# A change to a kernel

A Trainium2 kernel in raw Bass. Each change is traced through the code before it is run; then its result is given, and at the end why.

## The inputs

From the reference program:

~~~python
D_MODEL = 1024
BATCH = 1
SEQ = 512
DEPTH = 1
SB_HEADS = 8
SB_HEAD_DIM = 64
SB_WIDTH = SB_HEADS * SB_HEAD_DIM
SB_BLOCK = 128
GDN_HEADS = 4
GDN_HEAD_DIM = 128
GDN_WIDTH = GDN_HEADS * GDN_HEAD_DIM
GDN_CONV = 4
GDN_CHUNK = 64
D_MIX = SB_WIDTH + GDN_WIDTH
D_IN = 3 * SB_WIDTH + 4 * GDN_WIDTH + 2 * GDN_HEADS
PEER_HEADS = 8
PEER_NKEYS = 128
PEER_EXPERTS = PEER_NKEYS * PEER_NKEYS
PEER_DKEY = 256
PEER_HALF = PEER_DKEY // 2
PEER_TOPK = 16
PEER_TOKEN_BLOCK = 128
EPS = 1e-6
kernel_name = 'hybrid_stickbreak_gdn_peer'
_drawn_inputs = setup_inputs
def setup_inputs(seed: int = 0) -> dict:
    key = jax.random.key(seed)
    ks = jax.random.split(key, 17)
    f32 = jnp.float32
    L = DEPTH
    def nrm(k, shape, scale):
        return jax.random.normal(k, shape, f32) * scale
    def gain(k, shape):
        return 1.0 + 0.02 * jax.random.normal(k, shape, f32)
    dt = jnp.exp(jax.random.uniform(ks[8], (L, GDN_HEADS), f32, math.log(1e-3), math.log(1e-1)))
    return {
        'x': jax.random.normal(ks[0], (BATCH, SEQ, D_MODEL), f32),
        'norm1_g': gain(ks[1], (L, D_MODEL)),
        'w_in': nrm(ks[2], (L, D_MODEL, D_IN), D_MODEL ** -0.5),
        'sb_q_norm_g': gain(ks[3], (L, SB_HEAD_DIM)),
        'sb_k_norm_g': gain(ks[4], (L, SB_HEAD_DIM)),
        'sb_out_norm_g': gain(ks[5], (L, SB_HEAD_DIM)),
        'gdn_conv_w': nrm(ks[6], (L, GDN_CONV, 3 * GDN_WIDTH), GDN_CONV ** -0.5),
        'gdn_a_log': jnp.log(jax.random.uniform(ks[7], (L, GDN_HEADS), f32, 1.0, 16.0)),
        'gdn_dt_bias': dt + jnp.log(-jnp.expm1(-dt)),
        'gdn_out_norm_g': gain(ks[9], (L, GDN_HEAD_DIM)),
        'w_out': nrm(ks[10], (L, D_MIX, D_MODEL), D_MIX ** -0.5),
        'norm2_g': gain(ks[11], (L, D_MODEL)),
        'peer_w_q': nrm(ks[12], (L, D_MODEL, PEER_HEADS * PEER_DKEY), D_MODEL ** -0.5),
        'peer_keys1': nrm(ks[13], (L, PEER_HEADS, PEER_NKEYS, PEER_HALF), PEER_HALF ** -0.5),
        'peer_keys2': nrm(ks[14], (L, PEER_HEADS, PEER_NKEYS, PEER_HALF), PEER_HALF ** -0.5),
        'peer_u': nrm(ks[15], (L, PEER_EXPERTS, D_MODEL), D_MODEL ** -0.5),
        'peer_v': nrm(ks[16], (L, PEER_EXPERTS, D_MODEL), PEER_TOPK ** -0.5),
    }
def setup_inputs(seed=0):
    import zlib
    import numpy as np
    out = dict(_drawn_inputs(seed))
    spreads = {}
    factors = {'sb_q_norm_g': 5.552,
     'sb_k_norm_g': 6.448,
     'sb_out_norm_g': 3.399,
     'gdn_out_norm_g': 15.256,
     'norm2_g': 13.034}
    for name, (base, spread) in spreads.items():
        noise = np.random.default_rng([zlib.crc32(name.encode()), seed]).standard_normal(out[name].shape)
        drawn = base * np.exp(spread * noise) if base else spread * noise
        out[name] = __import__('jax').numpy.asarray(drawn.astype(out[name].dtype))
    for name, factor in factors.items():
        out[name] = (out[name] * factor).astype(out[name].dtype)
    return out
~~~

## The kernel

This version passes the check below. Parts that the changes do not touch are left out, as marked.

~~~python
import math
from contextlib import ExitStack
import concourse.bass as bass
from concourse import mybir
ALU = mybir.AluOpType
ACT = mybir.ActivationFunctionType
AX = mybir.AxisListType
F32 = mybir.dt.float32
I32 = mybir.dt.int32
U32 = mybir.dt.uint32
P = 128
D = 1024
T = 512
NT = T // P
DC = D // P
SBH, SBD = 8, 64
SBW = SBH * SBD
GH, GD = 4, 128
GW = GH * GD
CONV = 4
EPS = 1e-6
COL_GQ, COL_Z = 3 * SBW, 3 * SBW + 3 * GW
COL_AB = COL_Z + GW
PH, NKEYS, HALF, TOPK = 8, 128, 128, 16
KEY_BITS = 7
NS = 2 * PH
SEL = PH * TOPK
NEG = -1.0e30
LOWEST = -3.0e38
NL = 7
KB = 256
GT = 2
NG = NT // GT
TG = GT * P
BLOCK_COL = {"gq": COL_GQ, "gk": COL_GQ + GW, "gv": COL_GQ + 2 * GW, "z": COL_Z,
             "sq": 0, "sk": SBW, "sv": 2 * SBW}
CHANNELS = ("gq", "gk", "gv")
BLOCKS = [["gk", "gq", "gv", "z", "sk", "sq", "sv"], ["sk", "sq", "sv", "gk", "gq", "gv", "z"]]
WCOLS = 256
NBLK = 2 * len(BLOCKS[0])
NUNIT = 2 * NBLK
WRING = [3, 2]
AT_ONCE = [4, 2, 1, 1]
def step_heads(t, i):
    n = AT_ONCE[t]
    return [i % 2 + 2 * (hh + n * (i // 2)) for hh in range(n)]
UH = 2
UK = UH * TOPK
NQ = P // UK
LAG = UK + 4
UNITS = NT * PH // UH
ZG, ZW = 36, 32
CHOOSE_AT, CHOOSE_EVERY = SEL - 20, 14
LINKS = 13
def link_places():
    at = {}
    first = {(i, h): (i - 1) * SEL + CHOOSE_AT + CHOOSE_EVERY * h for i in range(1, NT) for h in range(PH)}
    first.update({(0, h): 24 + CHOOSE_EVERY * (h - 3) for h in range(3, PH)})
    first[0, 2] = 9
    for choice, n in first.items():
        for link in range(LINKS):
            at.setdefault(n + link, []).append(choice + (link,))
    for link in range(LINKS):
        at.setdefault(1 + link // 2, []).append((0, 1, link))
    return at
LINK_AT = link_places()
CHOICES = [(0, 0)] + sorted({choice[:2] for links in LINK_AT.values() for choice in links})
SOFT_BEFORE = 8
WEIGH_BEFORE, WEIGH_AFTER = [UK - 4, UK - 3, UK - 2], [1, 2, 3]
PAIRS = 9 * UK
QUAD = 4
QUADS = (NT * SEL - PAIRS) // QUAD
QUAD_ROWS = 9
SINGLE = NT * SEL - QUAD
HEAD_SOFT = 6
SOFT = {UK * (k + 1) - SOFT_BEFORE: k for k in range(PAIRS // UK)}
def consumed():
    count, out = 0, {}
    for n in range(NT * SEL + LAG):
        k, j = divmod(n - LAG, UK)
        if 0 <= k < PAIRS // UK and j % NQ == NQ - 1:
            for jj in range(j - NQ + 1, j + 1):
                count += 1
                out["v", k * UK + jj] = count
        q = (n - QUAD_ROWS - PAIRS) // QUAD
        if (n - QUAD_ROWS) % QUAD == 0 and 0 <= q < QUADS:
            for j in range(QUAD):
                count += 1
                out["pair", PAIRS + QUAD * q + j] = count
    return out
CONSUMED = consumed()
PAIR_KB = [130 + 8 * a for a in range(9)] + [48 + 8 * a for a in range(4)] + [16 + 8 * a for a in range(4)] + [203]
def pair_slots():
    free = {}
    for a in range(5):
        free[13 + a] = max(CONSUMED["v", n] for n in range(PAIRS) if n % 10 in (2 * a, 2 * a + 1))
    out, turns = {}, [0] * len(PAIR_KB)
    for n in range(PAIRS, NT * SEL):
        p = n - PAIRS
        slot = p if p < 13 else min(free, key=free.get)
        turns[slot] += 1
        out[n] = slot, turns[slot], free.get(slot, 0)
        free[slot] = CONSUMED["pair", n]
    return out
PAIR_AT = pair_slots()
def spread(main, extra):
    out, j = [], 0
    for i, m in enumerate(main):
        out.append(m)
        want = len(extra) * (i + 1) // len(main)
        out += extra[j:want]
        j = want
    return out
def unit(g, u):
    b, k = divmod(u, 2)
    return BLOCKS[g][b // 2], b % 2, k
def unit_of(g, name, part, k):
    return 4 * BLOCKS[g].index(name) + 2 * part + k
def inverse(t):
    return [("bc", t, 0), ("kk", t, 0)] + [(kind, t, lv) for lv in range(NL) for kind in ("x", "y")]
def recur(t):
    return [("nw", t, 0), ("vn", t, 0), ("os", t, 0), ("st", t, 0), ("on", t, 0)]
def stick(tiles, ahead):
    steps = [(t, i) for t in tiles for i in range(SBH // AT_ONCE[t])]
    out = []
    for k in range(len(steps) + ahead + 1):
        for kind, behind in (("z", 0), ("r", ahead), ("o", ahead + 1), ("sp", 1)):
            if 0 <= k - behind < len(steps):
                out.append((kind,) + steps[k - behind])
    return out
STICKS = [step[1:] for tiles in ([0, 1], [2, 3]) for step in stick(tiles, 2) if step[0] == "z"]
def route(t):
    return [("h2T", t, 0), ("h2T", t, 1), ("q", t, 0), ("q", t, 1), ("s", t, 0), ("q", t, 2), ("s", t, 1),
            ("q", t, 3), ("s", t, 2), ("s", t, 3)]
def first_group():
    after = {0: [("ga", 0, 0)], 1: [("silu", 0, 0), ("ga", 0, 1)], 4: [("silu", 0, 3), ("sqr", 0, 0)],
             5: [("ss", 0, 0), ("silu", 0, 4), ("ga", 0, 2)], 8: [("silu", 0, 7), ("sqr", 0, 1)],
             9: [("ss", 0, 1), ("silu", 0, 8)],
             10: [("silu", 0, 9), ("qk", 0, 0), ("qk", 1, 0)], 13: [("mv", 0, 0)], 14: [("mv", 1, 0), ("mk", 0, 0)],
             15: [("mk", 1, 0)], 18: [("sn", 0, 1)], 19: [("sn", 1, 1)], 20: [("sback", 0, 1)],
             21: [("sback", 1, 1)], 22: [("sn", 0, 0)], 23: [("sn", 1, 0)], 24: [("sback", 0, 0)], 25: [("sback", 1, 0)]}
    head, late = [], []
    for u in range(NUNIT):
        at = head if u <= 5 else late
        at.append(("proj", 0, u))
        at += after[u] if u in after else [("silu", 0, u - 1)] if 1 <= u <= 12 else []
    chains = []
    for a, b in zip(inverse(0), inverse(1)):
        chains += [a, b]
    out = [("xsq", 0, 0), ("xsc", 0, 0)] + [("ht", 0, i) for i in range(DC)] + head + spread(late, chains)
    out += [("z", 0, 0), ("z", 0, 1), ("nw", 0, 0), ("sp", 0, 0), ("r", 0, 0), ("vn", 0, 0), ("sp", 0, 1), ("r", 0, 1),
            ("o", 0, 0), ("os", 0, 0), ("o", 0, 1), ("osn", 0, 0), ("on", 0, 0), ("nw", 1, 0), ("st", 0, 0),
            ("z", 1, 0), ("z", 1, 1), ("sp", 1, 0), ("sp", 1, 1), ("mix", 0, 0), ("mix", 0, 1), ("r", 1, 0),
            ("wo", 0, 0), ("add", 0, 0), ("wo", 0, 1), ("add", 0, 1), ("n2", 0, 0), ("vn", 1, 0), ("z", 1, 2),
            ("os", 1, 0), ("st", 1, 0), ("h2T", 0, 0), ("h2T", 0, 1), ("r", 1, 1), ("sp", 1, 2), ("z", 1, 3), ("q", 0, 0),
            ("sp", 1, 3), ("s", 0, 0), ("choose", 0, 0), ("o", 1, 0), ("o", 1, 1), ("r", 1, 2), ("o", 1, 2),
            ("r", 1, 3), ("o", 1, 3), ("osn", 1, 0), ("on", 1, 0)]
    out += [("q", 0, 1), ("s", 0, 1), ("mix", 1, 0), ("mix", 1, 1), ("wo", 1, 0), ("wo", 1, 1), ("add", 1, 0), ("add", 1, 1),
            ("n2", 1, 0), ("xsq", 1, 0), ("q", 0, 2), ("s", 0, 2)]
    return out + [("h2T", 1, 0), ("h2T", 1, 1), ("q", 1, 0), ("s", 1, 0), ("q", 1, 1), ("s", 1, 1)]
HELD = {("st", 1, 0): 1, ("add", 1, 0): 8, ("add", 1, 1): 8, ("n2", 1, 0): 8}
LAST_QUERIES = {26: ("q", 0, 3), 27: ("s", 0, 3), 28: ("q", 1, 2), 29: ("s", 1, 2), 30: ("q", 1, 3), 31: ("s", 1, 3)}
def second_group():
    out = [("ht", 1, i) for i in range(DC)]
    norms = {5: [("sn", 2, 1)], 7: [("sback", 2, 1)], 8: [("sback", 3, 1)], 9: [("sn", 2, 0)],
             11: [("sback", 2, 0), ("sback", 3, 0)]}
    for u in range(12):
        out.append(("proj", 1, u))
        out += norms.get(u, [])
    out += stick([2, 3], 2) + [("osn", 2, 0), ("ga", 1, 0)]
    for u in range(12, NUNIT):
        out.append(("proj", 1, u))
        if 13 <= u <= 24:
            out.append(("silu", 1, u - 1))
        out += {13: [("ga", 1, 1)], 16: [("sqr", 1, 0)], 17: [("ss", 1, 0)], 18: [("ga", 1, 2)], 20: [("sqr", 1, 1)],
                23: [("ss", 1, 1)]}.get(u, [])
    cost = {"ht": 0.4, "proj": 1.7, "silu": 0.0, "sp": 0.5, "r": 0.5, "ga": 0.5, "sqr": 0.0, "ss": 0.7, "x": 0.8, "y": 0.8, "add": 0.8, "sn": 0.9, "sback": 0.6, "o": 0.5, "bc": 1.2,
            "kk": 0.8, "qk": 0.8, "mk": 0.6, "mv": 0.6, "nw": 0.8, "os": 1.2, "on": 1.2, "mix": 0.6, "wo": 2.0}
    return [(step, cost.get(step[0], 1.0)) for step in out]
SCALE_AT, BEGIN = 32, 40
DELTA = 143
LEVELS = DELTA + 8
RECUR = LEVELS + 4 * NL
MIXED = RECUR + 20
END = MIXED + 14
# ... lines 186 to 198 left out
def places():
    at = {}
    steps = second_group()
    for n, step in LAST_QUERIES.items():
        at.setdefault(n, []).append(step)
    at.setdefault(SCALE_AT, []).append(("xsc", 1, 0))
    total, done = sum(c for _, c in steps), 0.0
    for step, c in steps:
        at.setdefault(BEGIN + int(done / total * (DELTA - BEGIN)), []).append(step)
        done += c
    for n, step in delta_places():
        at.setdefault(n, []).append(step)
    at.setdefault(END + 1, []).append(("n2", 2, 0))
    for j, step in enumerate(route(2)):
        at.setdefault(END + 9 + 3 * j, []).append(step)
    at.setdefault(END + 26, []).append(("n2", 3, 0))
    for j, step in enumerate(route(3)):
        at.setdefault(END + 38 + 2 * j, []).append(step)
    return at
def banks_of(step, turn):
# ... lines 219 to 236 left out
    if kind in ("mix", "wo") or kind == "sback" and t >= GT:
        return [2 + turn % 2]
    if kind in ("ht", "proj", "ss", "sback") or kind == "ga" and i != 1:
        return [turn % 4 if t == 0 or kind == "sback" else 2 + turn % 2]
    return []
def layer_kernel(nc, x, norm1_g, w_in, w_ab, sb_q_norm_g, sb_k_norm_g, sb_out_norm_g, gdn_conv_w, gdn_a_log,
                 gdn_dt_bias, gdn_out_norm_g, w_out, norm2_g, peer_w_q, keys_t, peer_u, peer_v, peer_uv, out):
    x_d = x[0].rearrange("(t p) d -> p t d", p=P)
    out_d = out[0].rearrange("(t p) d -> p t d", p=P)
    w_out_d = w_out[0].rearrange("(c p) n -> p c n", p=P)
    w_q_d = peer_w_q[0].rearrange("(c p) n -> p c n", p=P)
    u_d, v_d = peer_u[0], peer_v[0]
    BEFORE, AT = first_group(), places()
    ORDER = BEFORE + [step for n in sorted(AT) for step in AT[n]]
    USE, filled_so_far, turn = {}, [0] * 8, 0
    for step in ORDER:
        got = banks_of(step, turn)
        for slot, b in enumerate(got):
            filled_so_far[b] += 1
            USE[step + (slot,)] = (b, filled_so_far[b])
        turn += len(got) == 1 and step[0] not in ("kk", "x", "mk", "nw", "qk", "y", "mv", "vn", "os", "st", "z", "o")
    BEFORE_USES = {b: max(n for step, (bb, n) in USE.items() if bb == b) for b in range(8)}
    UNITS_DONE = [step for step in ORDER if step[0] == "proj" and unit(step[1], step[2])[0] in CHANNELS]
    NORMED = [step for step in ORDER if step[0] == "sn"]
    with ExitStack() as ctx:
        def sb(name, shape, dt=F32):
            return ctx.enter_context(nc.sbuf_tensor(name, shape, dt))
        def sem(name):
            return ctx.enter_context(nc.semaphore(name))
        arena = sb("arena", [P, 211 * KB])
        def at(kb, *shape):
            n = math.prod(shape)
            o = int(kb * KB)
            v = arena[:, o:o + n]
            if len(shape) == 2:
                v = v.rearrange("p (a b) -> p a b", a=shape[0])
            elif len(shape) == 3:
                v = v.rearrange("p (a b c) -> p a b c", a=shape[0], b=shape[1])
            return v
        xs = at(0, NT, D)
        S = at(189, GH, P)
        lv_mask = at(191, NL, P)
        sv = [at(194.5, GT, SBW), at(166, GT, SBW)]
        skT = [at(198.5, SBH // 2, TG), at(162, SBH // 2, TG)]
        swap = at(202.5, P)
        sb_mask, nones = at(186, P), at(186.5, P)
        wab = at(187.5, DC, 2 * GH)
        halo = at(187.75, 3 * GH, CONV - 1)
        rs_k, rq, rq2, brs, lnrs = (at(188 + 0.0625 * i, NT, GH) for i in range(5))
        xsc, xss = at(188.375, NT), at(188.5625, NT)
        ea, nea = at(188.4375, GH), at(188.5, GH)
        hT = [at(16, DC, TG), at(138, DC, TG)]
        wbuf = [[at(24 + 8 * i, DC, WCOLS) for i in range(3)], [at(146 + 8 * i, DC, WCOLS) for i in range(2)]]
        junk = [[at(16, D), at(20, D)], [at(170, D), at(174, D)]]
        diag = [at(126, GT, P), at(178, GT, P)]
        raw = [[at(138, TG + CONV - 1), at(139.03125, TG + CONV - 1)], [at(134, TG + CONV - 1), at(135.03125, TG + CONV - 1)]]
        conv = [[at(140.25, TG), at(141.25, TG)], [at(182, TG), at(183, TG)]]
        gkT = [at(112, GH, TG), at(162, GH, TG)]
        gqT = [at(116, GH, TG), at(166, GH, TG)]
        gvT = [at(120, GH, TG), at(170, GH, TG)]
        ztok = [at(170, GT, GW), at(174, GT, GW)]
        stage = {"sk": [at(142.25, GT, SBW), at(174, GT, SBW)], "sq": [at(146.25, GT, SBW), at(178, GT, SBW)]}
        squares = [at(150.25, GT, SBW), at(182, GT, SBW)]
        gsq = [at(154.25, GH, TG), at(178, GH, TG)]
        sqT = [at(174, SBH // 2, TG), at(170, SBH // 2, TG)]
        ez = [[at(122, 512), at(124, 512)], [at(174, 512), at(176, 512)]]
        sp_ = [ez[0], [at(178, 512), at(180, 512)]]
        wts = [[at(126, 512), at(128, 512)], [at(182, 512), at(184, 512)]]
        osb = [at(178, GT, SBW), at(130, GT, SBW)]
        og = [at(182, GT, GW), at(134, GT, GW)]
        def of_tiles(i0, i1, i2, i3):
            return [at(k, GH, P) for k in (i0, i1, i2, i3)]
        decT, kbT, AT_, TI, XW = (of_tiles(48 + 2 * i, 58 + 2 * i, 138 + 2 * i, 110 + 2 * i if i < 4 else 194.5) for i in range(5))
        TT, qdT, attnT = (of_tiles(96 + 2 * i, 80 + 2 * i, 148 + 2 * i, 196.5 + 2 * i) for i in range(3))
        kd, kbe, vb, nwT = (of_tiles(102 + 2 * i, 86 + 2 * i, 154 + 2 * i, 154 + 2 * i) for i in range(4))
        nv = of_tiles(110, 94, 182, 182)
        og_sq = [at(k, GW) for k in (205, 209, 184, 184)]
        osb_sq = [at(203, SBW), at(207, SBW), at(182, GT, SBW)]
        mixT = [at(k, DC, P) for k in (203, 207, 118, 118)]
        h2 = [at(102, D)] * (NT - 1) + [xs[:, 0]]
        w_out_s = [[at(48 + 4 * c, D) for c in range(DC)], [at(k, D) for k in (194.5, 198.5, 178, 110, 114, 162, 166, 170)]]
        w_q_h = [[at(k + 4 * c, NS * HALF // 2) for c in range(DC)] for k in (16, 138)]
        w_q_s = [at(138 + 8 * c, NS * HALF) for c in range(DC)]
        keysT = at(130, NS, NKEYS)
        UB, VB = 8, 10
        v_row = [at(16 + 4 * i if i < 8 else 203 + 4 * (i - 8), D) for i in range(VB)]
        u_row = [at(48 + 4 * i, D) for i in range(UB)]
        pair_row = [at(k, 2 * D) for k in PAIR_KB]
        FIRST = 8
        first_row = [at(k, D) for k in (122, 126, 174, 80, 84, 170, 178, 182)]
        EARLY, EARLY_AT = 8, 29
        zrows = [at(80, UK * ZG), at(84.5, UK * ZG)]
        eid = [at(89 + 0.5 * i, SEL).bitcast(U32) for i in range(2)]
        gates = [at(90 + 0.5 * i, SEL) for i in range(2)]
        dots, gel, wt = (at(91 + 0.5 * i, SEL) for i in range(3))
        eidT = [at(92.5 + 0.125 * i, UK).bitcast(U32) for i in range(2 * PH // UH)]
        wT = at(93.5, UK)
        top = at(94, 2, TOPK)
        topi = at(94.25, 2, TOPK).bitcast(U32)
        best, esum, erec = (at(94.5 + i * 0.0625, TOPK) for i in (0, 3, 4))
        ids = at(94.5625, 2 * TOPK)
        pos = at(95, TOPK).bitcast(U32)
        posk, code = at(95.0625, 2, TOPK).bitcast(U32), at(95.1875, 2, TOPK).bitcast(U32)
        rest = at(96, 2, NKEYS)
        cand, crest = at(97, TOPK * TOPK), at(98, TOPK * TOPK)
        differ = at(99, 2 * TOPK * TOPK).bitcast(U32).rearrange("p (a m n) -> p a m n", a=2, m=TOPK)
        g2b = at(106, D)
        diag_w = [at(106 + 2 * i, QUAD, P) for i in range(2)]
        quad_w = [at(94.8125 + 0.0625 * i, QUAD) for i in range(2)]
        qs = [at(110, NS, P), at(122, NS, P)]
        h2T = [at(k, DC, P) for k in (118, 182, 118, 118)]
        iota = sb("iota", [P, TOPK], U32)
        ident = sb("ident", [P, P])
        ones = sb("ones", [P, P])
        ntri_ge = sb("ntri_ge", [P, P])
        tri_gt = sb("tri_gt", [P, P])
        tri_le = sb("tri_le", [P, P])
        causal_add = sb("causal_add", [P, P])
        g1c = sb("g1c", [P, DC])
        sgc = sb("sgc", [P, 3])
        ggc = sb("ggc", [P, 1])
        cwc = sb("cwc", [P, 3 * GH, CONV])
        abc = sb("abc", [P, 2 * GH])
        st = sb("st", [P, 4, 32])
        quarter = st[:, 3, 32 - NQ:]
        ab = sb("ab", [P, NT, 2 * GH])
        gt = sb("gt", [P, 10, NT, GH])
        g_, beta, ngc, egc, nbe, ekd, etot, gt1, gt2, gt3 = (gt[:, i] for i in range(10))
        psum = ctx.enter_context(nc.psum_tensor("psum", [P, 8, 512], F32))
        bank = [psum[:, i] for i in range(8)]
        h2p = [psum[:, b:b + 2].rearrange("p a b -> p (a b)") for b in (4, 4, 4, 0)]
        y_bank = [(6, 7)] * (NT - 1) + [(2, 3)]
        u_in = [sem(f"u_in{i}") for i in range(UB)]
        v_in = [sem(f"v_in{i}") for i in range(VB)]
        first_in = [sem(f"first_in{i}") for i in range(FIRST)]
        pair_in = [sem(f"pair_in{i}") for i in range(len(PAIR_KB))]
        last_in = [sem(f"last_in{i}") for i in range(QUAD)]
        w_block_in = [[sem(f"w{g}{i}_in") for i in range(WRING[g])] for g in range(NG)]
        x_in = [sem(f"x{t}_in") for t in range(NT)]
        bank_full = [sem(f"bank{b}_full") for b in range(8)]
        bank_read = [sem(f"bank{b}_read") for b in range(8)]
        s = {n: sem(n) for n in (
            "ident_rdy", "consts", "g1_in", "par_in", "wab_in", "wout_in", "wo_part", "wq_in", "keys_in", "g2_in",
            "xss_rdy", "diag_rdy", "conv_done", "silu_done", "gsq_rdy", "rs_rdy", "gate_dve", "gate_act",
            "sq_rdy", "snorm", "qd_rdy", "decT_add", "dec_rdy", "s_rdy", "on_rdy", "osq_rdy", "osn_rdy",
            "l_rdy", "sp_rdy", "r_ps",
            "h2_rdy", "h2p_rdy", "e_out", "u_free", "v_free",
            "linked", "weighed", "gel_rdy", "z_clear", "e_head", "recip", "gel4", "scaled", "spread", "y_half", "y_out", "last_out", "stored")}
        def filled(kind, t, i=0, slot=0):
            b, n = USE[kind, t, i, slot]
            return bank_full[b], n
        def read(kind, t, i=0, slot=0):
            b, n = USE[kind, t, i, slot]
            return bank_read[b], n
        def bank_for(kind, t, i=0, slot=0):
            return bank[USE[kind, t, i, slot][0]]
        def heads(v):
            return v.rearrange("p (h i) -> p h i", h=GH)
        def half_of(v, lv, second):
            return v.rearrange("p (n two z) -> p n two z", two=2, z=1 << lv)[:, :, second]
        def halves_of(v, lv, second):
            return v.rearrange("p h (n two z) -> p (h n) two z", two=2, z=1 << lv)[:, :, second]
        def linked(t, h, link):
            return s["linked"], CHOICES.index((t, h)) * LINKS + link + 1
        def of(g):
            return slice(g * GT, (g + 1) * GT)
        def u_place(n):
            if n >= PAIRS:
                slot, turn_, _ = PAIR_AT[n]
                return pair_row[slot][:, 0:D], pair_in[slot], turn_
            if n < FIRST:
                return first_row[n], first_in[n], 1
            return u_row[n % UB], u_in[n % UB], (n - FIRST) // UB + 1
        def v_place(n):
            return v_row[n % VB], v_in[n % VB], n // VB + 1, CONSUMED["v", n - VB] if n >= VB else 0
        def unit_rows(j):
            group, place = j % NQ, j // NQ
            return group, place, group * (UK // NQ) + place
        pars = [(cwc[:], gdn_conv_w),
                (abc[:, 0:GH], gdn_a_log[0].partition_broadcast(P)),
                (abc[:, GH:2 * GH], gdn_dt_bias[0].partition_broadcast(P)),
                (ggc[:], gdn_out_norm_g[0].rearrange("(p o) -> p o", o=1))]
        for k, g in enumerate((sb_q_norm_g, sb_k_norm_g, sb_out_norm_g)):
            for half in range(2):
                pars.append((sgc[half * SBD:(half + 1) * SBD, k:k + 1], g[0].rearrange("(p o) -> p o", o=1)))
        block = ctx.enter_context(nc.Block())
        @block.sync
        def _(sp):
            def w_block(g, b):
                block_ = BLOCK_COL[BLOCKS[g][b // 2]] // WCOLS + b % 2
                slot = b % WRING[g]
                if b >= WRING[g]:
                    sp.wait_ge(*filled("proj", g, 2 * (b - WRING[g]) + 1))
                sp.dma_start(wbuf[g][slot], w_in[block_]).then_inc(w_block_in[g][slot], 16)
# ... lines 431 to 491 left out
        def _(pool):
            pool.memset(ones[:], 1.0)
            pool.drain()
            def tri(dst, src, op, base, cm, step, fill):
                return pool.affine_select(out=dst, in_=src, compare_op=op, fill=fill, base=base,
                                          pattern=[[step, P]], channel_multiplier=cm)
# ... lines 498 to 500 left out
            pool.memset(causal_add[:], 0.0)
            pool.memset(lv_mask, 1.0)
            pool.memset(halo, 0.0)
            pool.drain()
            tri(ntri_ge[:], nones, ALU.is_ge, 0, 1, -1, 0.0)
            tri(tri_gt[:], ones[:], ALU.is_gt, 0, 1, -1, 0.0)
            tri(tri_le[:], ones[:], ALU.is_ge, 0, -1, 1, 0.0)
            tri(causal_add[:], causal_add[:], ALU.is_ge, 0, -1, 1, NEG)
            tri(sb_mask, sb_mask, ALU.is_gt, 0, -1, 1, NEG)
            pool.affine_select(out=quarter, in_=ones[:, 0:NQ], compare_op=ALU.is_ge, fill=0.0, base=0,
                               pattern=[[-UK, NQ]], channel_multiplier=1)
            for lv in range(NL):
                z = 1 << lv
                n = P // (2 * z)
                m = lv_mask[:, lv].rearrange("p (b h z) -> p b h z", b=n, h=2)
                pool.memset(m[:, :, 1], 0.0)
                pool.drain()
                pool.affine_select(out=m, in_=m, compare_op=ALU.is_ge, fill=0.0, base=-z,
                                   pattern=[[-2 * z, n], [0, 2], [0, z]], channel_multiplier=1)
                pool.drain()
                pool.affine_select(out=m, in_=m, compare_op=ALU.is_ge, fill=0.0, base=2 * z - 1,
                                   pattern=[[2 * z, n], [0, 2], [0, z]], channel_multiplier=-1)
            pool.affine_select(out=quarter, in_=quarter, compare_op=ALU.is_ge, fill=0.0, base=UK - 1,
                               pattern=[[UK, NQ]], channel_multiplier=-1)
            pool.tensor_copy(swap.rearrange("p (r q) -> p r q", q=NQ), ident[:].rearrange("p (q r) -> p r q", q=NQ))
            pool.iota(iota[:], pattern=[[NKEYS, TOPK]], base=0, channel_multiplier=0,
                      allow_small_or_imprecise_dtypes=True)
            pool.drain()
            pool.engine_nop().then_inc(s["consts"], 1)
            def gather_u(i, c):
                n = i * SEL + c
                if c % TOPK == 0:
                    pool.wait_ge(*linked(i, c // TOPK, 11))
                if n == 0:
                    pool.wait_ge(*filled("o", 1, SBH // AT_ONCE[1] - 1))
                elif n == 3:
                    pool.wait_ge(*filled("st", 1))
                elif n == 5:
                    pool.wait_ge(s["on_rdy"], 2)
                elif n == 6:
                    for half in range(2):
                        pool.wait_ge(*filled("mix", 1, half))
                elif FIRST <= n < FIRST + UB - 1:
                    pool.wait_ge(s["wo_part"], n - FIRST + 1)
                elif n == FIRST + UB - 1:
                    pool.wait_ge(*filled("wo", 1, 1))
                if n >= FIRST + UB:
                    pool.wait_ge(s["u_free"], n - UB + 1)
                row, landed, _ = u_place(n)
                pool.indirect_dma_start(row, None, u_d, bass.IndirectOffsetOnAxis(ap=eid[i % 2][:, c:c + 1], axis=0)
                                        ).then_inc(landed, 16)
            def gather_v(k, j):
                n = k * UK + j
                at_ = unit_rows(j)[2]
                if j == 0:
                    pool.wait_ge(*linked(k * UH // PH, k * UH % PH + UH - 1, 12))
                row, landed, _, free = v_place(n)
                if free > 0:
                    pool.wait_ge(s["v_free"], free)
                pool.indirect_dma_start(row, None, v_d,
                                        bass.IndirectOffsetOnAxis(ap=eidT[k % (2 * PH // UH)][:, at_:at_ + 1], axis=0)
                                        ).then_inc(landed, 16)
            def gather_pair(n):
                i, c = divmod(n, SEL)
                slot, _, free = PAIR_AT[n]
                if c % TOPK == 0:
                    pool.wait_ge(*linked(i, c // TOPK, 11))
                if n == PAIRS:
                    pool.wait_ge(*filled("s", NT - 1, 3))
                elif n == PAIRS + 1:
                    pool.wait_ge(*filled("q", NT - 1, 3))
                elif 9 <= n - PAIRS < 13:
                    pool.wait_ge(s["u_free"], PAIRS - UB + 2 * (n - PAIRS - 9) + 2)
                if free:
                    pool.wait_ge(s["v_free"], free)
                which = bass.IndirectOffsetOnAxis(ap=eid[i % 2][:, c:c + 1], axis=0)
                if n < SINGLE:
                    pool.indirect_dma_start(pair_row[slot], None, peer_uv, which).then_inc(pair_in[slot], 16)
                else:
                    pool.indirect_dma_start(pair_row[slot][:, 0:D], None, u_d, which).then_inc(pair_in[slot], 16)
            for n in range(NT * SEL):
                if n >= PAIRS:
                    gather_pair(n)
                else:
                    gather_u(*divmod(n, SEL))
                if n == UK // 2:
                    pool.memset(zrows[0], 0.0)
                    pool.memset(zrows[1], 0.0).then_inc(s["z_clear"], 1)
                if n == EARLY_AT:
                    pool.wait_ge(*filled("q", 1, 1))
                if EARLY_AT <= n < EARLY_AT + EARLY:
                    gather_v(*divmod(n - EARLY_AT, UK))
                if LAG + EARLY <= n < LAG + PAIRS:
                    gather_v(*divmod(n - LAG, UK))
            for n in range(SINGLE, NT * SEL):
                i, c = divmod(n, SEL)
                pool.indirect_dma_start(pair_row[PAIR_AT[n][0]][:, D:2 * D], None, v_d,
                                        bass.IndirectOffsetOnAxis(ap=eid[i % 2][:, c:c + 1], axis=0)
                                        ).then_inc(last_in[n - SINGLE], 16)
        @block.tensor
        def _(pe):
            def claim(kind, t, i=0, slot=0):
                b, n = USE[kind, t, i, slot]
                if n > 1:
                    pe.wait_ge(bank_read[b], n - 1)
                return bank[b]
            def project(g, u):
                name, part, k = unit(g, u)
                slot, b = u // 2 % WRING[g], u // 2
                ps = claim("proj", g, u)
                if k == 0:
                    pe.wait_ge(w_block_in[g][slot], 16 * (b // WRING[g] + 1))
                w = wbuf[g][slot]
                for dc in range(DC):
                    if u == 0:
                        pe.wait_ge(*read("ht", g, dc))
                    if name in CHANNELS:
                        mm = pe.matmul(ps[:, 0:TG], w[:, dc, k * P:(k + 1) * P], hT[g][:, dc], start=dc == 0, stop=dc == DC - 1)
                    else:
                        mm = pe.matmul(ps[:, 0:WCOLS], hT[g][:, dc, k * P:(k + 1) * P], w[:, dc], start=dc == 0, stop=dc == DC - 1)
                mm.then_inc(filled("proj", g, u)[0], 1)
            def gate_steps(g, i):
                if i == 0:
                    ps = claim("ga", g, 0)
                    pe.wait_ge(s["wab_in"], 16)
                    for dc in range(DC):
                        pe.wait_ge(*read("ht", g, dc))
                    for k in range(GT):
                        for dc in range(DC):
                            mm = pe.matmul(ps[:, k * 2 * GH:(k + 1) * 2 * GH], hT[g][:, dc, k * P:(k + 1) * P], wab[:, dc],
                                           start=dc == 0, stop=dc == DC - 1)
                    mm.then_inc(filled("ga", g, 0)[0], 1)
                elif i == 2:
                    ps = claim("ga", g, 2)
                    pe.wait_ge(s["consts"], 1)
                    pe.wait_ge(s["gate_dve"], 3 * g + 2)
                    gall = g_[:, of(g)].rearrange("p t h -> p (t h)")
                    n = GT * GH
                    pe.matmul(ps[:, 0:n], tri_le[:], gall, start=True, stop=True)
                    pe.matmul(ps[:, n:2 * n], tri_gt[:], gall, start=True, stop=True)
                    pe.matmul(ps[:, 2 * n:3 * n], ones[:], gall, start=True, stop=True).then_inc(filled("ga", g, 2)[0], 1)
            def attention(kind, t, i):
                n, w = STICKS.index((t, i)), AT_ONCE[t] * P
                width = (t + 1) * w
                g = t // GT
                if kind == "z":
                    ps = claim("z", t, i)
                    if i == 0:
                        pe.wait_ge(s["consts"], 1)
                        for tt in range(g * GT, t + 1):
                            pe.wait_ge(*read("sback", tt, 1))
                        pe.wait_ge(*read("sback", t, 0))
                    pe.matmul(ps[:, t * w:width], ident[:], sb_mask.unsqueeze(1).to_broadcast([P, AT_ONCE[t], P]),
                              start=True, stop=False, skip_group_check=True)
                    for kb in range(t + 1):
                        for hh, h in enumerate(step_heads(t, i)):
                            r = slice((h % 2) * SBD, (h % 2 + 1) * SBD)
                            mm = pe.matmul(ps[:, kb * w + hh * P:kb * w + (hh + 1) * P],
                                           skT[kb // GT][r, h // 2, kb % GT * P:(kb % GT + 1) * P],
                                           sqT[g][r, h // 2, t % GT * P:(t % GT + 1) * P],
                                           start=False, stop=False, skip_group_check=True)
                    mm.then_inc(filled("z", t, i)[0], 1)
                elif kind == "r":
                    ps, src = bank_for("z", t, i), sp_[g][n % 2]
                    pe.wait_ge(s["sp_rdy"], n + 1)
                    mm = pe.matmul(ps[:, 0:width], ntri_ge[:], src[:, 0:width], start=False, stop=t == 0, skip_group_check=True)
                    for k2 in range(1, t + 1):
                        mm = pe.matmul(ps[:, 0:k2 * w].rearrange("p (k c) -> p k c", k=k2), nones,
                                       src[:, k2 * w:(k2 + 1) * w].unsqueeze(1).to_broadcast([P, k2, w]),
                                       start=False, stop=k2 == t, skip_group_check=True)
                    mm.then_inc(s["r_ps"], 1)
                else:
                    ps = claim("o", t, i)
                    if i == 0:
                        for u in range(unit_of(g, "sv", 0, 0), unit_of(g, "sv", 1, 1) + 1):
                            pe.wait_ge(*read("proj", g, u))
                    pe.wait_ge(*read("z", t, i))
                    for hh, h in enumerate(step_heads(t, i)):
                        for kb in range(t + 1):
                            mm = pe.matmul(ps[:, hh * SBD:(hh + 1) * SBD], wts[g][n % 2][:, kb * w + hh * P:kb * w + (hh + 1) * P],
                                           sv[kb // GT][:, kb % GT, h * SBD:(h + 1) * SBD], start=kb == 0, stop=kb == t)
                    mm.then_inc(filled("o", t, i)[0], 1)
            def delta(kind, t, i):
                g = t // GT
# ... lines 685 to 774 left out
            def step_(kind, t, i):
# ... lines 776 to 793 left out
                elif kind == "sback":
                    ps = claim("sback", t, i)
                    pe.wait_ge(s["snorm"], NORMED.index(("sn", min(t, GT), i)) + 1)
                    for c in range(SBH // 2):
                        mm = pe.transpose(ps[:, c * P:(c + 1) * P], stage["sk" if i else "sq"][t // GT][:, t % GT, c * P:(c + 1) * P],
# ... lines 799 to 802 left out
                elif kind == "mix":
                    ps = claim("mix", t, i)
                    if i == 0:
                        pe.wait_ge(s["osn_rdy"], min(t, GT) + 1)
                    else:
                        pe.wait_ge(s["on_rdy"], t + 1)
# ... lines 809 to 864 left out
            def load_y(i):
                if 0 < i < NT - 1:
                    pe.wait_ge(s["y_out"], 2 * i)
                else:
                    for b in y_bank[i]:
                        pe.wait_ge(bank_read[b], BEFORE_USES[b])
                for half in range(2):
                    pe.wait_ge(*read("wo", i, half))
                    pe.matmul(bank[y_bank[i][half]], swap, xs[:, i, half * 512:(half + 1) * 512], start=True,
                              stop=False, skip_group_check=True)
# ... lines 875 to 893 left out
            def quad_rows(q):
                pe.wait_ge(s["spread"], q + 1)
                for j in range(QUAD):
                    n = PAIRS + QUAD * q + j
                    i, c = divmod(n, SEL)
                    if n >= SINGLE:
                        pe.wait_ge(last_in[n - SINGLE], 16)
# ... lines 901 to 908 left out
            for step in BEFORE:
                step_(*step)
            for n in range(NT * SEL + LAG):
                i, c = divmod(n - LAG - 2, SEL)
                if c == 0 and 0 <= i < NT - 1:
                    load_y(i)
                if n == (NT - 1) * SEL:
                    load_y(NT - 1)
                for step in AT.get(n, []):
                    step_(*step)
                k, j = divmod(n - LAG, UK)
                if 0 <= k < PAIRS // UK and j % NQ == NQ - 1:
                    rows(k, j - NQ + 1)
# ... lines 922 to 925 left out
        def _(act):
# ... lines 927 to 963 left out
            def silu(g, u):
                name, part, k = unit(g, u)
                n = UNITS_DONE.index(("proj", g, u))
                act.wait_ge(s["conv_done"], n + 1)
                dst = {"gk": gkT, "gq": gqT, "gv": gvT}[name][g][:, 2 * part + k]
                act.activation(dst, conv[g][n % 2], ACT.Silu).then_inc(s["silu_done"], 1)
# ... lines 970 to 1102 left out
            def soft(k):
                v = gates[k * UK // SEL % 2][:, k * UK % SEL:k * UK % SEL + UK]
                act.wait_ge(*linked(k * UH // PH, k * UH % PH + UH - 1, 7))
                act.activation(v, v, ACT.Exp).then_inc(s["e_out"], 1)
            def finish(i):
                for half in range(2):
                    if half:
                        act.wait_ge(s["v_free"], SEL * (i + 1))
                    else:
                        act.wait_ge(s["y_half"], i + 1)
                    act.copy(xs[:, i, half * 512:(half + 1) * 512], bank[y_bank[i][half]]).then_inc(s["y_out"], 1)
            def load_h2(i):
                act.wait_ge(s["h2_rdy"], i + 1)
                if 0 < i < NT - 1:
                    act.wait_ge(s["u_free"], i * SEL)
                else:
                    for b in (4, 5) if i == 0 else (0, 1):
                        act.wait_ge(bank_read[b], BEFORE_USES[b])
                for half in range(2):
                    ins = act.copy(h2p[i][:, half * 512:(half + 1) * 512], h2[i][:, half * 512:(half + 1) * 512])
                ins.then_inc(s["h2p_rdy"], 1)
            def gelu(k):
                c = slice(k % (SEL // UK) * UK, (k % (SEL // UK) + 1) * UK)
                act.wait_ge(s["u_free"], (k + 1) * UK)
                act.activation(gel[:, c], dots[:, c], ACT.Gelu).then_inc(s["gel_rdy"], 1)
            def soft_head(hp):
                i, c = divmod(PAIRS + TOPK * hp, SEL)
                v = gates[i % 2][:, c:c + TOPK]
                act.preload_act_table_set("natural_log_exp_and_others")
                act.wait_ge(*linked(i, c // TOPK, 7))
                act.activation(v, v, ACT.Exp, accum_out=esum[:, 4 + hp % 4:5 + hp % 4]).then_inc(s["e_head"], 1)
                act.preload_act_table_set("gelu_and_others")
            def gelu_quad(q):
                n = PAIRS + QUAD * q
                c = n % SEL
                act.wait_ge(s["u_free"], n + QUAD)
                act.activation(gel[:, c:c + QUAD], dots[:, c:c + QUAD], ACT.Gelu).then_inc(s["gel4"], 1)
            def spread_quad(q):
                act.wait_ge(s["scaled"], q + 1)
                if q >= 2:
                    act.wait_ge(s["v_free"], CONSUMED["pair", PAIRS + QUAD * (q - 1) - 1])
                for j in range(QUAD):
                    ins = act.activation(diag_w[q % 2][:, j], swap, ACT.Copy, scale=quad_w[q % 2][:, j:j + 1])
                ins.then_inc(s["spread"], 1)
            for step in BEFORE:
                step_(*step)
            for n in range(NT * SEL + 1):
                i, c = divmod(n, SEL)
                if i and c == 0 and i < NT - 1:
                    load_h2(i)
# ... lines 1153 to 1160 left out
                if n == PAIRS + 10:
                    load_h2(NT - 1)
                if i in (1, 2) and c == LAG:
                    finish(i - 1)
                if n == (NT - 1) * SEL + QUAD_ROWS + 2:
# ... lines 1166 to 1168 left out
                if n in SOFT:
                    soft(SOFT[n])
                for step in AT.get(n, []):
                    step_(*step)
            spread_quad(QUADS - 1)
# ... lines 1174 to 1179 left out
        def _(dve):
# ... lines 1181 to 1232 left out
            def gate_steps(g, i):
                tiles = of(g)
                if i == 0:
# ... lines 1236 to 1241 left out
                    dve.drain()
                    dve.scalar_tensor_tensor(gt2[:, tiles], gt1[:, tiles], -1.0, gt1[:, tiles], ALU.mult, ALU.min).then_inc(s["gate_dve"], 1)
                elif i == 1:
                    dve.wait_ge(s["gate_act"], 2 * g + 1)
                    dve.drain()
                    dve.scalar_tensor_tensor(gt1[:, tiles], gt1[:, tiles], 0.0, gt2[:, tiles], ALU.max, ALU.add)
                    dve.tensor_scalar(gt3[:, tiles], gt3[:, tiles], 1.0, None, ALU.add)
                    dve.tensor_scalar(nea, ea, -1.0, None, ALU.mult)
# ... lines 1250 to 1294 left out
            def attention(t, i):
                n, g = STICKS.index((t, i)), t // GT
                width = (t + 1) * AT_ONCE[t] * P
                e, z = ez[g][n % 2][:, 0:width], bank_for("z", t, i)[:, 0:width]
                dve.wait_ge(s["l_rdy"], n + 1)
                if n >= 2:
                    dve.wait_ge(s["r_ps"], n - 1)
                dve.scalar_tensor_tensor(sp_[g][n % 2][:, 0:width], z, 0.0, e, ALU.max, ALU.add).then_inc(s["sp_rdy"], 1)
            def delta(kind, t, i):
                g = t // GT
# ... lines 1305 to 1437 left out
            def choose(t, h, link):
# ... lines 1439 to 1445 left out
                if link == 0:
                    for a in range(2):
                        ins = dve.max(top[:, a, 0:8], scores[a])
                elif link == 1:
                    for a in range(2):
                        dve.max_index(topi[:, a, 0:8], top[:, a, 0:8], scores[a])
                        ins = dve.match_replace(rest[:, a], top[:, a, 0:8], scores[a], LOWEST)
                elif link == 2:
                    for a in range(2):
                        ins = dve.max(top[:, a, 8:16], rest[:, a])
                elif link == 3:
                    for a in range(2):
# ... lines 1458 to 1460 left out
                elif link == 4:
                    ins = dve.max(best[:, 0:8], cand)
                elif link == 5:
                    dve.max_index(pos[:, 0:8], best[:, 0:8], cand)
                    ins = dve.match_replace(crest, best[:, 0:8], cand, LOWEST)
                elif link == 6:
                    ins = dve.max(best[:, 8:16], crest)
                elif link == 7:
                    dve.max_index(pos[:, 8:16], best[:, 8:16], crest)
# ... lines 1470 to 1478 left out
                elif link == 10:
                    ins = dve.tensor_reduce(ids, differ.rearrange("p a m n -> p (a m) n"), AX.X, ALU.min)
                elif link == 11:
                    ins = dve.scalar_tensor_tensor(into_id[:, c], ids[:, 0:TOPK], float(NKEYS), ids[:, TOPK:], ALU.mult, ALU.add)
# ... lines 1483 to 1518 left out
            def weigh_head(hp):
                dve.wait_ge(s["e_head"], hp + 1)
                dve.reciprocal(erec[:, 4 + hp % 4:5 + hp % 4], esum[:, 4 + hp % 4:5 + hp % 4]).then_inc(s["recip"], 1)
            def scale_quad(q):
                n = PAIRS + QUAD * q
                i, c = divmod(n, SEL)
                hp = (n - PAIRS) // TOPK
                dve.wait_ge(s["gel4"], q + 1)
                dve.wait_ge(s["recip"], hp + 1)
                if q >= 2:
                    dve.wait_ge(s["spread"], q - 1)
                dve.scalar_tensor_tensor(quad_w[q % 2], gel[:, c:c + QUAD], erec[:, 4 + hp % 4:5 + hp % 4], gates[i % 2][:, c:c + QUAD],
                                         ALU.mult, ALU.mult).then_inc(s["scaled"], 1)
# ... lines 1532 to 1536 left out
            for n in range(NT * SEL):
                i, c = divmod(n, SEL)
                if i and c == 0:
                    dve.wait_ge(s["h2p_rdy"], i + 1)
# ... lines 1541 to 1543 left out
                for step in HELD:
                    if HELD[step] == n:
                        step_(*step)
                for step in AT.get(n, []):
                    step_(*step)
                for link in LINK_AT.get(n, []):
                    choose(*link)
                if UK <= n < PAIRS + UK and c % UK in WEIGH_AFTER:
# ... lines 1552 to 1561 left out
_OUTS = ((1, T, D), "float32")
def kernel(**inputs):
# ... lines 1564 to 1578 left out
    for name in ("x", "norm1_g", "w_in", "w_ab", "sb_q_norm_g", "sb_k_norm_g", "sb_out_norm_g", "gdn_conv_w", "gdn_a_log",
# ... lines 1580 to 1582 left out
        args.append(nc.dram_tensor(f"in_{name}", v.shape, _mybir.dt.from_np(v.dtype), kind="ExternalInput").ap())
    out = nc.dram_tensor("out_0", _OUTS[0], _mybir.dt.from_np(_np.dtype(_OUTS[1])), kind="ExternalOutput").ap()
# ... lines 1585 to 1588 left out
~~~

## The check

Each version is built for the chip and then run in the instruction-level simulator with its race detector on. The run must end, and the outputs must be finite and agree with the reference within bounds. A version can fail by a data race, a semaphore race, a deadlock, NaN or inf, wrong values, a read of memory that it has not written, or a refusal by the build. The simulator fills memory that was never written with NaN and refuses most reads of bytes that still belong to an earlier tile.

## Change 1, to the kernel above

~~~diff
--- before.py
+++ after.py
@@ -89,6 +89,14 @@
                 out["pair", PAIRS + QUAD * q + j] = count
     return out
 CONSUMED = consumed()
+def v_steps():
+    at = {}
+    for n in range(PAIRS):
+        step = EARLY_AT + n if n < EARLY else n + LAG + min(V_BEHIND, max(0, (n - 48) // 8))
+        at.setdefault(step, []).append(n)
+    return at
+EARLY, EARLY_AT, V_BEHIND = 8, 29, 6
+V_AT = v_steps()
 PAIR_KB = [130 + 8 * a for a in range(9)] + [48 + 8 * a for a in range(4)] + [16 + 8 * a for a in range(4)] + [203]
 def pair_slots():
     free = {}
@@ -324,7 +332,6 @@
         pair_row = [at(k, 2 * D) for k in PAIR_KB]
         FIRST = 8
         first_row = [at(k, D) for k in (122, 126, 174, 80, 84, 170, 178, 182)]
-        EARLY, EARLY_AT = 8, 29
         zrows = [at(80, UK * ZG), at(84.5, UK * ZG)]
         eid = [at(89 + 0.5 * i, SEL).bitcast(U32) for i in range(2)]
         gates = [at(90 + 0.5 * i, SEL) for i in range(2)]
@@ -588,10 +595,8 @@
                     pool.memset(zrows[1], 0.0).then_inc(s["z_clear"], 1)
                 if n == EARLY_AT:
                     pool.wait_ge(*filled("q", 1, 1))
-                if EARLY_AT <= n < EARLY_AT + EARLY:
-                    gather_v(*divmod(n - EARLY_AT, UK))
-                if LAG + EARLY <= n < LAG + PAIRS:
-                    gather_v(*divmod(n - LAG, UK))
+                for m in V_AT.get(n, []):
+                    gather_v(*divmod(m, UK))
             for n in range(SINGLE, NT * SEL):
                 i, c = divmod(n, SEL)
                 pool.indirect_dma_start(pair_row[PAIR_AT[n][0]][:, D:2 * D], None, v_d,
~~~

### Trace

1. The diff, hunk by hunk.
 - Hunk 1 adds `v_steps()`, moves `EARLY, EARLY_AT` to module level, adds `V_BEHIND = 6`, and builds `V_AT`, a map from Pool step to the v rows gathered there.
 - Hunk 2 deletes the local `EARLY, EARLY_AT = 8, 29`.
 - Hunk 3 replaces the two `if` tests in the Pool loop by `for m in V_AT.get(n, []): gather_v(*divmod(m, UK))`. It touches `v_row`, `v_in`, `eidT`, and the waits on `v_free` and `linked`.
 - `CONSUMED`, `PAIR_AT`, and the printed PE and Activation loops are unchanged.

2. Names. `v_steps` reads `EARLY`, `EARLY_AT` and `V_BEHIND` only when called. The call `V_AT = v_steps()` stands after the line that sets them, and `LAG`, `PAIRS` and `UK` are set above. The kernel body still reads `EARLY_AT` in `if n == EARLY_AT`, now from the module. The build finds every name.

3. Constants: UK = UH * TOPK = 32, NQ = 128 / 32 = 4, LAG = 36, PAIRS = 288, SEL = 128, NT * SEL = 512.

4. Does `V_AT` issue each v row once and in order?
 - Rows 0..7 go at steps 29..36.
 - Rows 8..55 have delay 0, because (n - 48) // 8 is at most 0, so row 8 is at step 44 and row 55 at 91.
 - Row 56 has delay 1, at step 93. Row 64 has delay 2, at 102.
 - Rows 96 and above have delay 6: row 96 at 138, row 287 at 329.
 - The delay never falls as n rises, so the steps rise strictly. All 288 rows appear once, and step 329 lies inside `range(512)`. Counts on `v_in` and the row order are as before.

5. Does a delayed `gather_v` read an `eidT` that has been rewritten? `eidT[k % 8]` first repeats at k = 8, which takes the buffer of unit 0. Unit 0 is rows 0..31, all with delay 0, so nothing moved there. If unit 9 is written too, tile 2 heads 2 and 3 are chosen from 236 + 28 = 264 onwards. Unit 1's last row, 63, goes at step 63 + 36 + 1 = 100. The body of `choose` that writes `eidT` is partly left out, so its own wait is not judged. The distance stays above 160 steps.

6. Does a `gather_v` wait for its own successor? It waits on `v_free` >= `CONSUMED["v", n - VB]`. For row 259 that is row 249, in the group 248..251, whose rows are all issued before 259. This wait alone needs nothing later in the v stream.

7. What do the pair gathers wait for? From n = 288 on, Pool runs `gather_pair(n)` first in the step and the `V_AT` rows after it. `gather_pair` contains `if free: pool.wait_ge(s["v_free"], free)`. These values come from the unchanged `consumed()`, so they have to be worked out.

8. `consumed()` by hand. A v group 4m..4m+3 is counted at n = LAG + 4m + 3 = 4m + 39.
 - m = 0 is at 39, giving counts 1..4.
 - m = 32 is at 167.
 - m = 64 is at 295, rows 256..259, counts 257..260.
 - The next event is the first quad, where n - 9 - 288 = 0, so n = 297. Rows 288..291 get 261..264.
 - At 299 the v group 260..263 gets 265..268. At 301 pairs 292..295 get 269..272.

9. `pair_slots()` by hand. For p = 0..12 (n = 288..300) the slot is p, and `free.get(slot, 0)` is 0 because only keys 13..17 exist, so there is no `v_free` wait. After them `free[0]` = 261, `free[4]` = 269 and `free[12]` = 285. Slots 13..17 carry 306, 308, 314, 316 and 300. At p = 13 (n = 301), `min(free, key=free.get)` picks slot 0, so `PAIR_AT[301]` holds free = 261.

10. Which v rows has Pool issued when it reaches `gather_pair(301)`? Rows of steps up to 300, that is m + 42 <= 300, so m <= 258. Row 259 has step 259 + 36 + min(6, 211 // 8 = 26) = 301. It sits in `V_AT[301]`, which is walked after `gather_pair(301)` in the same trip. Under the old code rows up to 300 - 36 = 264 would already have been issued.

11. Can `v_free` reach 261 without row 259? PE calls `rows(k, j - NQ + 1)` at n = 295, with n - LAG = 259, k = 8, j = 3. That is the group 256..259. The quad holding 288..291 comes at 297, after it in the same PE stream. The bodies of `rows` and `quad_rows` are partly left out, so the increment lines are unseen. The printed waits, however, treat `CONSUMED` as the exact count (`finish` waits for `SEL * (i + 1)`, `v_place` for `CONSUMED["v", n - VB]`). Under that count, 260 increments come through row 259 and the 261st is the first pair row's. So the count cannot pass 260 before row 259 is consumed, and consuming it needs data that no issued DMA brings.

12. Can Pool pass the wait in another way? The Trainium skill's big-picture page gives each engine its own instruction stream, and the `wait_ge` stands in Pool's stream before the gather of row 259. The debugging page names an unsatisfiable set of semaphore waits as a usual cause of a hang. The circle is: Pool waits for `v_free` >= 261; PE needs `v_in` of row 259 to get past the group of step 295; that DMA stands behind Pool's wait. It involves no timing, since even an infinitely fast PE stops at 256 consumed v rows, or at most 259.

13. Is anything met earlier? At n = 297..300 `gather_pair` waits on `u_free` for 280, 282, 284 and 286, plus 2 each. `u_free` follows dots over u rows up to 287, which are issued by step 287. Whether DVE at that point is held behind PE steps is in left-out lines. It could only make Pool stop sooner, in the same kind of hang. For 302, 303 and 304 the waits are 262..264, but they are not reached.

14. Do the delayed writes open a race? Each v write still waits for its old reader count and each pair slot for its `free`. Slot 13, which aliases `v_row[0]` and `v_row[1]`, waits for 306, after rows 280 and 281. The ordering is kept by counts, so the change harms progress and not data.

15. Weighing. Names, order, counts and buffer reuse hold. The one fault is the delay of 6, which puts row 259 right behind the wait at pair 301 that depends on it. It is met on every schedule. The forecast is that Pool stops at step 301, PE stops at the rows of step 295, and the run never ends. The remaining doubt is the unseen bodies of `rows` and `quad_rows`.

Verdict before the run: it deadlocks (chance of passing: 4 in 100).

### Result

The version deadlocked.

~~~text
DeadlockException: Deadlock detected!
simulate(): machine quiescent with 44 timeline(s) still parked — deadlock:
  core 0 I-11918: parked on SemWait { wait: SyncWait { sync_type: semaphore, id: 126, ant_name: Some("pair_in0"), wait_mode: sem_ge_imm, wait_value: Some(32), wait_reg: None }, receive_overhead_ns: 7 }
  core 0 I-203: parked on SemWait { wait: SyncWait { sync_type: semaphore, id: 218, ant_name: Some("y_out"), wait_mode: sem_ge_imm, wait_value: Some(5), wait_reg: None }, receive_overhead_ns: 0 }
  core 0 I-2532: parked on SemWait { wait: SyncWait { sync_type: semaphore, id: 207, ant_name: Some("v_free"), wait_mode: sem_ge_imm, wait_value: Some(261), wait_reg: None }, receive_overhead_ns: 8 }
  core 0 I-7025: parked on SemWait { wait: SyncWait { sync_type: semaphore, id: 117, ant_name: Some("v_in9"), wait_mode: sem_ge_imm, wait_value: Some(416), wait_reg: None }, receive_overhead_ns: 29 }
[cut]
~~~

## Trying a fix

Steps 8 to 11 found this circle. `v_free` 261 is the `gather_pair(301)` wait; `v_in9` 416 is row 259, whose use number is 259 // 10 + 1 = 26, times 16. `pair_in0` 32 is the second load of slot 0, that of pair 301. The message is cut after these.

~~~diff
--- before.py
+++ after.py
@@ -96,5 +96,5 @@
         at.setdefault(step, []).append(n)
     return at
-EARLY, EARLY_AT, V_BEHIND = 8, 29, 6
+EARLY, EARLY_AT, V_BEHIND = 8, 29, 5
 V_AT = v_steps()
 PAIR_KB = [130 + 8 * a for a in range(9)] + [48 + 8 * a for a in range(4)] + [16 + 8 * a for a in range(4)] + [203]
~~~

With a delay of 5, row 259 goes at step 300, before pair 301 waits. Rows 263, 267, 271, 275 and 279 go at 304, 308, 312, 316 and 320, before the waits of 305, 309, 313, 317 and 321; rows 283 and 287 also precede theirs. Counts and slots stay. The margin is one step, and a hidden wait in left-out DVE or PE lines is the remaining risk. Chance of passing: 89 in 100.

The patched version passed the check.

The patched version passed, which confirms the order at the hand-over to the pairs; it was not run on a chip. It cures the fault: row 259 is issued before Pool's wait, with every wait and count kept. It gives up one step of the delay on rows 96 to 287. Walking `V_AT` before `gather_pair(n)` in the same trip is another place to mend, though untested.

## Why change 1 failed

The rule comes from the code's issue order and counts: a wait in Pool's stream may count only events whose rows, of v or of the pairs, Pool has already issued. Before the change the fixed distance `LAG` kept this, since row 259 went out at step 295.

A chip would hang too (not run). Each engine has its own instruction stream, and the skill's debugging page names unsatisfiable semaphore waits as a cause of hangs.

The trace in hindsight. The forecast was right, and steps 9 to 11 decided it. Step 11 rested on the left-out bodies of `rows` and `quad_rows`; the parked waits bear out its count and the PE stop. Step 13 left open whether Pool might stop sooner at a `u_free` wait; the park at 261 shows it got past those. Step 5 left the `eidT` writer unseen; the patched version keeps a delay of 5 on rows 88 to 287 and passes.

To carry over. When a gather is moved later in an in-order issue stream, compare its new step with every wait already in that stream whose count includes the gather's own consumer or can be reached only after it, especially where one buffer scheme hands over to the next.
